# A change to a kernel

A Trainium2 kernel in raw Bass. Each change is traced through the code before it is run; then its result is given, and at the end why.

## The inputs

From the reference program:

~~~python
D_MODEL = 1024
BATCH = 1
SEQ = 512
DEPTH = 1
DEC_BATCH = 8
DEC_SEQ = 4
PAST_LEN = 256
PAGE_SIZE = 128
HEAD_DIM = 64
H_A = 6
H_B = 6
C_GROUPS = 4
C_GROUP_DIM = 64
W_A = H_A * HEAD_DIM
W_B = H_B * HEAD_DIM
W_C = C_GROUPS * C_GROUP_DIM
MIX_WIDTH = W_A + W_B + W_C
IN_WIDTH = 3 * W_A + 3 * W_B + 2 * W_C
MOBA_BLOCK = 256
MOBA_TOPK = 3
MOBA_QBLOCK = 64
SB_QBLOCK = 128
CHUNK = 128
D_FF = 4 * D_MODEL
DEEPNORM_ALPHA = (2 * DEPTH) ** 0.25
DEEPNORM_BETA = (8 * DEPTH) ** -0.25
LN_EPS = 1e-5
kernel_name = 'hymba_moba_stickbreak_gmlp_deepnorm_step'
_drawn_inputs = setup_inputs
def setup_inputs(seed: int = 0) -> dict:
    key = jax.random.key(seed)
    ks = jax.random.split(key, 24)
    n_pages = PAST_LEN // PAGE_SIZE
    n_used = DEC_BATCH * n_pages
    n_pool = n_used + n_used // 4
    f32 = jnp.float32
    nrm = lambda k, shape, s: jax.random.normal(k, shape, f32) * s
    cshape = (DEPTH, n_pool, PAGE_SIZE, H_A, HEAD_DIM)
    cshape_b = (DEPTH, n_pool, PAGE_SIZE, H_B, HEAD_DIM)
    page_table = jax.random.permutation(ks[6], n_pool)[:n_used].astype(jnp.int32).reshape(DEC_BATCH, n_pages)
    w_in = nrm(ks[7], (DEPTH, D_MODEL, IN_WIDTH), D_MODEL ** -0.5)
    col = jnp.arange(IN_WIDTH)
    is_value = ((col >= 2 * W_A) & (col < 3 * W_A)) | ((col >= 3 * W_A + 2 * W_B) & (col < 3 * W_A + 3 * W_B))
    w_in = w_in * jnp.where(is_value, DEEPNORM_BETA, 1.0).astype(f32)
    return {
        'x_prompt': nrm(ks[0], (BATCH, SEQ, D_MODEL), 1.0),
        'x_sample': nrm(ks[1], (DEC_BATCH, DEC_SEQ, D_MODEL), 1.0),
        'cache_k_a': nrm(ks[2], cshape, 1.0),
        'cache_v_a': nrm(ks[3], cshape, 1.0),
        'cache_k_b': nrm(ks[4], cshape_b, 1.0),
        'cache_v_b': nrm(ks[5], cshape_b, 1.0),
        'page_table': page_table,
        'ln_in_g': 1.0 + nrm(ks[8], (D_MODEL,), 0.02),
        'ln_in_b': nrm(ks[9], (D_MODEL,), 0.02),
        'w_in': w_in,
        'w_out': nrm(ks[10], (DEPTH, MIX_WIDTH, D_MODEL), MIX_WIDTH ** -0.5 * DEEPNORM_BETA),
        'w_spatial': nrm(ks[11], (DEPTH, C_GROUPS, CHUNK, CHUNK), CHUNK ** -0.5),
        'b_spatial': 1.0 + nrm(ks[12], (DEPTH, C_GROUPS, CHUNK), 0.1),
        'ln_c_g': 1.0 + nrm(ks[13], (DEPTH, C_GROUPS, C_GROUP_DIM), 0.02),
        'ln_c_b': nrm(ks[14], (DEPTH, C_GROUPS, C_GROUP_DIM), 0.02),
        'ln1_g': 1.0 + nrm(ks[15], (DEPTH, D_MODEL), 0.02),
        'ln1_b': nrm(ks[16], (DEPTH, D_MODEL), 0.02),
        'w_ff1': nrm(ks[17], (DEPTH, D_MODEL, D_FF), D_MODEL ** -0.5 * DEEPNORM_BETA),
        'w_ff2': nrm(ks[18], (DEPTH, D_FF, D_MODEL), D_FF ** -0.5 * DEEPNORM_BETA),
        'ln2_g': 1.0 + nrm(ks[19], (DEPTH, D_MODEL), 0.02),
        'ln2_b': nrm(ks[20], (DEPTH, D_MODEL), 0.02),
    }
def setup_inputs(seed=0):
    import zlib
    import numpy as np
    out = dict(_drawn_inputs(seed))
    spreads = {}
    factors = {'b_spatial': 2.86,
     'ln_c_b': 2.917,
     'ln1_g': 7.824,
     'ln1_b': 7.8,
     'ln2_g': 8.055,
     'ln2_b': 8.361}
    for name, (base, spread) in spreads.items():
        noise = np.random.default_rng([zlib.crc32(name.encode()), seed]).standard_normal(out[name].shape)
        drawn = base * np.exp(spread * noise) if base else spread * noise
        out[name] = __import__('jax').numpy.asarray(drawn.astype(out[name].dtype))
    for name, factor in factors.items():
        out[name] = (out[name] * factor).astype(out[name].dtype)
    return out
~~~

## The kernel

This version passes the check below. Parts that the changes do not touch are left out, as marked.

~~~python
from contextlib import ExitStack
import numpy as np
from concourse import mybir
ALU = mybir.AluOpType
ACT = mybir.ActivationFunctionType
AX_X = mybir.AxisListType.X
F32 = mybir.dt.float32
F32R = mybir.dt.float32r
I32 = mybir.dt.int32
P = 128
D_MODEL = 1024
KT = D_MODEL // P
SEQ = 512
NB = 8
NQ = 4
NS = NB * NQ
T = SEQ + NS
QT = SEQ // P
CUT = NS + 2 * P
WIDE = (T - CUT, CUT)
SAMPLES, PROMPT = slice(0, NS), slice(NS, T)
HD = 64
H = 6
PAIRS = H // 2
W_ATT = H * HD
GROUPS = 4
W_C = GROUPS * HD
PAST = 256
PAGE = 128
PAGES = PAST // PAGE
# ... lines 31 to 37 left out
assert max(SEQ, PAST + NQ) <= 2 * MOBA_BLOCK and MOBA_TOPK >= 2
SLOPES = [0.25, 0.0625, 0.015625, 0.00390625, 0.5, 0.125]
NEG = -1e30
SK = PAST + NS
IN_UNITS = 22
OUT_UNITS = D_MODEL // P
FG = 4
NG = D_FF // (P * FG)
FF_UNITS = 2 * NG * FG
UNITS = IN_UNITS + OUT_UNITS + FF_UNITS
# ... lines 48 to 54 stand in the diff
Y_ORDER = (0, 1, QT, 2, 3)
def tile_cols(t):
    return SAMPLES if t == QT else slice(NS + P * t, NS + P * (t + 1))
def _pack(*sizes):
    at, out = 0, {}
    for name, cols in sizes:
        out[name] = (at, cols)
        at += cols
    return out, at
# ... lines 64 to 69 stand in the diff
                 k_a_sample, v_a_sample, k_b_sample, v_b_sample, v_c_sample):
    n_pool = cache_k_a.shape[0]
    key_pages = (cache_k_a, cache_k_b)
    value_pages = [c.rearrange("l n p h d -> (l n) p (h d)") for c in (cache_v_a, cache_v_b)]
    x_rows = [x_prompt[0, t * P:(t + 1) * P, :] for t in range(QT)]
# ... lines 75 to 80 left out
    with ExitStack() as ctx:
        def sb(name, shape, dt=F32, to=None):
            return (to or ctx).enter_context(nc.sbuf_tensor(name, shape, dt))
        def sem(name):
            return ctx.enter_context(nc.semaphore(name))
        cst = sb("cst", [P, CONSTS])
        h_hi = sb("h_hi", [P, KT, T], F32R)
        h_lo = sb("h_lo", [P, KT, T], F32R)
        m_hi = sb("m_hi", [P, KT, T], F32R)
        m_lo = sb("m_lo", [P, KT, T], F32R)
        w_raw = sb("w_raw", [P, STAGE, KT * P])
        w_hi = sb("w_hi", [P, RING, KT * P], F32R)
        w_lo = sb("w_lo", [P, RING, KT * P], F32R)
        lnp = sb("lnp", [P, 4, KT])
        eps = sb("eps", [P, 1])
        warm = sb("warm", [P, 1])
        qbd = [sb(f"qbd{y}", [P, NB, PAIRS, 32]) for y in range(2)]
        dist_r = sb("dist_r", [P, SEQ], F32R)
        sid_r = sb("sid_r", [P, H, P], F32R)
# ... lines 100 to 108 stand in the diff
        ph = ExitStack()
        xin = sb("xin", [P, QT + 1, D_MODEL], to=ph)
        x_n = sb("x_n", [P, KT, T], to=ph)
        dist = sb("dist", [P, SEQ], to=ph)
# ... lines 113 to 116 left out
        x_sh = sb("x_sh", [P, QT + 1], to=ph)
        ph.close()
        after_x = ExitStack()
        z_c = sb("z_c", [P, 4, T], to=after_x)
# ... lines 121 to 141 stand in the diff
        vsq = sb("vsq", [P, QT + 1, W_C], to=sa)
        v_s = sb("v_s", [P, 4, (QT + 1) * GROUPS], to=sa)
        lnc = sb("lnc", [P, 2, W_C], to=sa)
# ... lines 145 to 158 stand in the diff
        mean_b = sb("mean_b", [P, T], to=ff)
        sd_b = sb("sd_b", [P, T], to=ff)
        rstd_b = sb("rstd_b", [P, T], to=ff)
        sq = sb("sq", [P, KT, CUT], to=ff)
        r_sum = sb("r_sum", [P, T], to=ff)
        sq_sum = sb("sq_sum", [P, T], to=ff)
        relu = sb("relu", [P, FG, T], to=ff)
        hid = sb("hid", [P, 2, T], to=ff)
        wo = ExitStack()
        wo_hi = sb("wo_hi", [P, OUT_UNITS - RING, KT * P], F32R, to=wo)
        wo_lo = sb("wo_lo", [P, OUT_UNITS - RING, KT * P], F32R, to=wo)
# ... lines 170 to 178 left out
        acc = ctx.enter_context(nc.psum_tensor("acc", [P, 4, 512], F32))
        s_bank = [ctx.enter_context(nc.psum_tensor(f"s_bank{j}", [P, 512], F32)) for j in range(2)]
        t_bank = ctx.enter_context(nc.psum_tensor("t_bank", [P, 512], F32))
        o_bank = ctx.enter_context(nc.psum_tensor("o_bank", [P, 512], F32))
# ... lines 183 to 188 stand in the diff
        x_loaded = [sem(f"x_loaded{j}") for j in range(QT + 1)]
        const_loaded, const2_loaded, s_const_loaded = sem("const_loaded"), sem("const2_loaded"), sem("s_const_loaded")
        pages_loaded = sem("pages_loaded")
        x_stat = sem("x_stat")
# ... lines 193 to 202 left out
        hi_done, lo_done = sem("hi_done"), sem("lo_done")
# ... lines 204 to 211 left out
        kv_out = [sem(f"kv_out{j}") for j in range(2)]
        s_ready = sem("s_ready")
        row_maxed, max_ready = sem("row_maxed"), sem("max_ready")
        p_written = sem("p_written")
        rsum_inverted = sem("rsum_inverted")
        stick_left = sem("stick_left")
        p_scaled = sem("p_scaled")
        pt_ready, pt_read = sem("pt_ready"), sem("pt_read")
        o_ready = sem("o_ready")
        mhi_ready, m_ready = sem("mhi_ready"), sem("m_ready")
        gelu_done = sem("gelu_done")
        vt_ready, vt_read = sem("vt_ready"), sem("vt_read")
        vt_zero, wbd_zero = sem("vt_zero"), sem("wbd_zero")
        v_steps, v_sq = sem("v_steps"), sem("v_sq")
        g_loaded, wsp_ready = sem("g_loaded"), sem("wsp_ready")
        mix_ready = sem("mix_ready")
# ... lines 228 to 234 stand in the diff
        s_stick_left = sem("s_stick_left")
        s_scaled = sem("s_scaled")
        s_probs_turned, s_probs_copied = sem("s_probs_turned"), sem("s_probs_copied")
        s_values_done = sem("s_values_done")
# ... lines 239 to 264 left out
        def xt_banks(k):
            a, b = ((acc[:, 2, :], acc[:, 3, :]), (t_bank[:, :], o_bank[:, :]))[k % 2]
            return a[:, 0:SEQ], b[:, 0:NS]
        def out_bank(q):
            return acc[:, (q + 2) % 4, 0:WIDE[OUT_ORDER[q][0]]]
        def item(n):
            i, s = divmod(n, 8)
            return i, s, s // 2, s % 2, P * (s // 2 + 1)
        OWN = (slice(0, HD), slice(HD, P))
        Q_PARTS = (slice(0, 2 * P), slice(2 * P, SEQ))
# ... lines 275 to 278 left out
        def y_banks(o):
            return ((s_bank[0][:, :], s_bank[1][:, :]), (t_bank[:, :], o_bank[:, :]),
                    (acc[:, 2, :], acc[:, 3, :]))[o % 3]
        def last_bank(q):
            return acc[:, q % (4 if q < KT else 2), 0:WIDE[1 - q // KT]]
        TURNS = [(0, 0), (0, 1), (1, 0), (1, 1), (2, 0), (2, 1), (3, 0), (4, 0), (3, 1), (4, 1)]
# ... lines 285 to 291 stand in the diff
        MLP_HEAD = [("up", 0), ("up", 1), ("down", 0)]
        MLP_BODY = [("up", 2), ("down", 1), ("up", 3), ("down", 2)]
        MLP_ROUNDS = (NG - 2) // 2
        MLP_TAIL = [("last", NG - 1)]
        UPS, DOWNS = FG, KT
        FF0 = IN_UNITS + OUT_UNITS
        def act_reads(n):
            return min(n, IN_UNITS)
        def dve_reads(n):
            return min(n, IN_UNITS) + 2 * max(0, n - IN_UNITS)
        OUT_ORDER = [(0, m) for m in range(RING)] + [(1, 0)] + [(0, m) for m in range(RING, KT)] \
# ... lines 303 to 320 left out
        def _(sp):
            at, n = CONST["ident"]
            for t in X_ORDER[:2]:
                sp.dma_start(x_rows_sb(t), x_rows[t]).then_inc(x_loaded[t], 16)
            sp.dma_start(cst[:, at:at + n], consts[:, at:at + n]).then_inc(const_loaded, 16)
            sp.dma_start(lnp[:, :, :], ln_cols).then_inc(const_loaded, 16)
            for t in X_ORDER[2:]:
                sp.dma_start(x_rows_sb(t), x_rows[t]).then_inc(x_loaded[t], 16)
            def load_unit(u, slot, count):
                if count is not None:
                    sp.wait_ge(lo_done, count)
                sp.dma_start(w_raw[:, slot, :], weights[u]).then_inc(w_loaded[slot], 16)
            def load_first(u):
                load_unit(u, u % STAGE, u - STAGE + 1 if u >= STAGE else None)
            def load_keys(n):
# ... lines 336 to 342 stand in the diff
            sp.dma_start(dist[:, :], consts[:, CONSTS:CONSTS + SEQ]).then_inc(const2_loaded, 16)
# ... lines 344 to 350 stand in the diff
            for n in range(2):
                load_keys(n)
            for u in range(8, IN_UNITS + 1):
                load_first(u)
            sp.wait_ge(p_written, 8 * (2 * PAIRS - 1))
            sp.wait_ge(kv_turned, 3 * (2 * PAIRS - 1))
            sp.wait_ge(z_copied, 2 * PAIRS - 1)
            for n in range(2, 4):
# ... lines 359 to 387 stand in the diff
                for j in range(FG):
                    load_unit(c["unit"] + j, (FF0 + j) % STAGE, c["unit"] + (j - STAGE + 1))
            mlp(sp, segment)
            for j, row in enumerate((ln2_g, ln2_b)):
                sp.dma_start(ln2[:, j, :], row.to_broadcast([P, D_MODEL])).then_inc(ln2_loaded, 16)
            def store(o, j, done, count):
                t = Y_ORDER[o]
                dst = y_prompt[0, P * t:P * (t + 1), :] if t < QT else y_sample.rearrange("b t d -> (b t) d")
                sp.wait_ge(done, count)
                sp.dma_start(dst[:, 512 * j:512 * (j + 1)],
# ... lines 398 to 405 left out
            sp.wait_ge(y_written, 16 * 2 * (QT + 1))
            for j in range(2):
                sp.wait_ge(kv_out[j], 16 * 6)
            sp.wait_ge(samples_written, 16 * 5)
        @block.gpsimd
        def _(pool):
            def lo_part(slot, stage, u):
                pool.wait_ge(hi_done, u + 1)
                pool.tensor_tensor(w_lo[:, slot, :], w_raw[:, stage, :],
                                   w_hi[:, slot, :].bitcast(F32), ALU.subtract).then_inc(lo_done, 1)
# ... lines 416 to 433 left out
            def keep_samples(i):
                y, p = divmod(i, PAIRS)
# ... lines 436 to 439 left out
                for h in range(2):
                    r = slice(HD * h, HD * (h + 1))
                    pool.tensor_copy(qbd[y][r, :, p, 8 * p + NQ * h:8 * p + NQ * (h + 1)],
                                     z_q[i % 2][r, SAMPLES].rearrange("d (b q) -> d b q", q=NQ)).then_inc(q_copied, 1)
                    pool.wait_ge(q_copied, 2 * i + h + 1)
                pool.tensor_copy(k_new[y][:, p, :], z_kv[i % 2][:, 0, SAMPLES]).then_inc(z_copied, 1)
# ... lines 446 to 452 stand in the diff
                if u >= 7 and (u - 7) % 3 == 0 and (u - 7) // 3 < 6:
                    pool.wait_ge(lo_done, u + 1)
                    keep_samples((u - 7) // 3)
            pool.wait_ge(m_ready, 6)
            pool.wait_ge(kv_out[0], 16 * 6)
            pool.wait_ge(kv_out[1], 16 * 6)
# ... lines 459 to 461 left out
            for g in range(GROUPS):
                j, g2 = divmod(g, 2)
# ... lines 464 to 466 left out
            for b in range(NB):
                pool.dma_start(wbd[NQ * b:NQ * (b + 1), :, NQ * b:NQ * (b + 1)],
                               w_spatial[0:NQ, :, 0:NQ]).then_inc(g_loaded, 16)
            pool.wait_ge(g_loaded, 16 * (3 + GROUPS + NB))
# ... lines 471 to 473 left out
            for u in range(IN_UNITS + RING, FF0):
                pool.wait_ge(hi_done, u + 1)
                pool.tensor_tensor(wo_lo[:, u - IN_UNITS - RING, :], w_raw[:, u % STAGE, :],
                                   wo_hi[:, u - IN_UNITS - RING, :].bitcast(F32), ALU.subtract).then_inc(lo_done, 1)
            for u in range(FF0, FF0 + RING):
                lo_part(u % RING, u % STAGE, u)
# ... lines 480 to 488 left out
            def segment(kind, par, prev, c):
# ... lines 490 to 492 left out
                for j in range(FG):
                    lo_part((FF0 + j) % RING, (FF0 + j) % STAGE, c["unit"] + j)
# ... lines 495 to 505 left out
        def _(act):
            def hi_part(slot, stage, u, used, loaded):
                if used is not None:
                    act.wait_ge(half_done, used)
                act.wait_ge(w_loaded[stage], loaded)
                act.activation(w_hi[:, slot, :], w_raw[:, stage, :], ACT.Copy).then_inc(hi_done, 1)
            def hi_unit(u):
                hi_part(u % RING, u % STAGE, u, 2 * (u - RING + 1) if u >= RING else None, 16 * (u // STAGE + 1))
            act.wait_ge(zeroed, 1)
            act.activation(warm[:, :], eps[:, :], ACT.Sqrt)
            for o in range(QT + 2):
# ... lines 517 to 524 left out
                elif o:
# ... lines 526 to 531 left out
            for k in range(1, KT, 2):
                act.wait_ge(xt_ready, k + 1)
                for dst, src in zip((PROMPT, SAMPLES), xt_banks(k)):
                    act.activation(x_n[:, k, dst], src, ACT.Identity, bias=lnp[:, 1, k:k + 1],
# ... lines 536 to 542 left out
            def read_half(u):
                i, j = divmod(u, 3)
                act.wait_ge(half_done, 2 * u + 1)
                src = acc[:, 0, 0:WIDE[0]]
                if u >= 18:
                    act.activation(z_c[:, C_TILE[u - 18], halves(0)], src, ACT.Copy).then_inc(acc_act, 1)
# ... lines 549 to 554 left out
                if j == 0:
                    act.activation(z_q[i % 2][:, halves(0)], src, ACT.Copy, scale=SCALE).then_inc(acc_act, 1)
                else:
                    act.activation(z_kv[i % 2][:, j - 1, halves(0)], src, ACT.Copy).then_inc(acc_act, 1)
            def stack_q_hi(i, part):
# ... lines 560 to 562 left out
                if i:
                    act.wait_ge(s_ready, 8 * (i - 1) + 4 * (part + 1))
                for h in range(2):
                    src = z_q[i % 2][OWN[h], NS + cols.start:NS + cols.stop]
                    for order in range(2):
                        act.activation(q_st[OWN[h ^ order], h, order, cols], src, ACT.Copy).then_inc(q_stack_hi, 1)
            def stack_k_hi(i):
                act.wait_ge(acc_act, 3 * i + 2)
                act.wait_ge(acc_dve, 3 * i + 2)
                for h in range(2):
                    act.activation(k_st(i)[OWN[h], h, :], z_kv[i % 2][OWN[h], 0, PROMPT], ACT.Copy).then_inc(k_stack_hi, 1)
            for u in range(3):
                read_half(u)
                hi_unit(u + RING)
# ... lines 577 to 579 left out
                elif u == 1:
                    stack_k_hi(0)
            def probs(n):
                i, s, t, h, L = item(n)
                b = n % 2
                if i < PAIRS:
                    act.wait_ge(max_ready, n + 1)
                else:
                    act.wait_ge(s_ready, n + 1)
                    act.wait_ge(p_scaled, n - 1)
                    act.activation(keep[:, b, 0:L], s_bank[b][:, 0:L], ACT.Sigmoid, scale=-1.0)
                if n >= 3:
                    act.wait_ge(pt_ready, n - 2)
                if i < PAIRS:
                    act.activation(prob[:, n % 3, 0:L], s_bank[b][:, 0:L], ACT.Exp, bias=nmx[:, b:b + 1],
                                   accum_out=rsum[:, b:b + 1]).then_inc(p_written, 1)
                else:
                    act.activation(prob[:, n % 3, 0:L], s_bank[b][:, 0:L], ACT.Sigmoid).then_inc(p_written, 1)
# ... lines 598 to 602 left out
            for n in range(ITEMS + 4):
                i, s = divmod(n, 8)
                if n < ITEMS:
                    probs(n)
                if n < ITEMS and s < 2:
                    act.wait_ge(kv_turned, 3 * i + s + 1)
                    if i >= 2:
                        act.wait_ge(kv_out[i % 2], 32 * (i // 2))
                    y, p = divmod(i, PAIRS)
                    dst = (k_tok, v_tok)[s][i % 2]
                    act.activation(dst[:, :, :], acc[:, 3, :], ACT.Copy).then_inc(kv_act, 1)
                    act.wait_ge(kv_act, 2 * i + s + 1)
                    act.dma_start(kv_prompt[y][s][:, :, P * p:P * (p + 1)], dst[:, :, :]).then_inc(kv_out[i % 2], 16)
                if 2 <= n < ITEMS + 2:
# ... lines 617 to 620 left out
                if n == ITEMS + 1:
# ... lines 622 to 624 left out
                if n < ITEMS:
# ... lines 626 to 629 left out
                    if s in (2, 5, 7):
                        u = 3 * (i + 1) + (2, 5, 7).index(s)
                        hi_unit(u + RING)
                    if i + 1 < 2 * PAIRS and s == 4:
# ... lines 634 to 638 left out
            def s_softmax(g):
# ... lines 640 to 645 left out
                else:
                    act.wait_ge(s_scores_done, g + 1)
                    act.wait_ge(s_scaled, g)
                    act.activation(s_keep[:, :], t_bank[:, 0:SK], ACT.Sigmoid, scale=-1.0)
                    act.activation(s_prob[:, :], t_bank[:, 0:SK], ACT.Sigmoid).then_inc(s_probs_written, 1)
            act.wait_ge(m_ready, 6)
# ... lines 652 to 657 left out
            act.wait_ge(acc_act, IN_UNITS)
            act.wait_ge(acc_dve, IN_UNITS)
# ... lines 660 to 665 left out
            for gi in range(1, 5):
                g = gi - 1
                y, grp = divmod(g, 2)
                act.wait_ge(s_probs_turned, g + 1)
                act.activation(s_pt[:, 0:2, :], o_bank[:, 0:2 * P], ACT.Copy).then_inc(s_probs_copied, 1)
                act.activation(s_pt[0:NS, 2, :], o_bank[0:NS, 2 * P:3 * P], ACT.Copy).then_inc(s_probs_copied, 1)
# ... lines 672 to 685 left out
                act.activation(m_hi[:, 3 * y:3 * y + 3, 16 * grp:16 * (grp + 1)],
                               s_bank[1][:, 0:48].rearrange("p (t c) -> p t c", c=16), ACT.Copy).then_inc(s_hi_done, 1)
# ... lines 688 to 693 left out
            for u in range(IN_UNITS + RING, FF0):
                act.wait_ge(w_loaded[u % STAGE], 16 * (u // STAGE + 1))
                act.activation(wo_hi[:, u - IN_UNITS - RING, :], w_raw[:, u % STAGE, :], ACT.Copy).then_inc(hi_done, 1)
# ... lines 697 to 702 left out
            def mean_copy(hf):
                act.wait_ge(mean_ready, hf + 1)
                act.activation(mean_b[:, halves(hf)], s_bank[hf][:, 0:WIDE[hf]], ACT.Copy).then_inc(mean_copied, 1)
# ... lines 706 to 767 left out
        def _(dve):
# ... lines 769 to 806 left out
            def read_half(u):
                i, j = divmod(u, 3)
                dve.wait_ge(half_done, 2 * u + 2)
                src = acc[:, 1, 0:WIDE[1]]
                if u >= 18:
                    dve.tensor_copy(z_c[:, C_TILE[u - 18], halves(1)], src).then_inc(acc_dve, 1)
# ... lines 813 to 818 left out
                if j == 0:
                    dve.tensor_scalar(z_q[i % 2][:, halves(1)], src, SCALE, None, ALU.mult).then_inc(acc_dve, 1)
                else:
                    dve.tensor_copy(z_kv[i % 2][:, j - 1, halves(1)], src).then_inc(acc_dve, 1)
# ... lines 823 to 842 left out
            def row_max(n):
                i, s, t, h, L = item(n)
                b = n % 2
                dve.wait_ge(s_ready, n + 1)
                dve.tensor_reduce(mx[:, b:b + 1], s_bank[b][:, 0:L], AX_X, ALU.max).then_inc(row_maxed, 1)
                dve.wait_ge(row_maxed, n + 1)
                dve.tensor_scalar(nmx[:, b:b + 1], mx[:, b:b + 1], -1.0, None, ALU.mult).then_inc(max_ready, 1)
            def normalise(n):
                i, s, t, h, L = item(n)
                b = n % 2
                dve.wait_ge(p_written, n + 1)
                dve.reciprocal(rinv[:, b:b + 1], rsum[:, b:b + 1]).then_inc(rsum_inverted, 1)
                dve.wait_ge(rsum_inverted, n + 1)
                dve.tensor_scalar(prob[:, n % 3, 0:L], prob[:, n % 3, 0:L], rinv[:, b:b + 1], None,
                                  ALU.mult).then_inc(p_scaled, 1)
            def stick(n):
                i, s, t, h, L = item(n)
                b = n % 2
                dve.wait_ge(p_written, n + 1)
# ... lines 862 to 864 left out
                dve.wait_ge(stick_left, n - 8 * PAIRS + 1)
                dve.tensor_tensor(prob[:, n % 3, 0:L - 1], prob[:, n % 3, 0:L - 1], left[:, b, 1:L],
                                  ALU.mult).then_inc(p_scaled, 1)
            dve.wait_ge(const2_loaded, 32)
            for n in range(ITEMS + 4):
# ... lines 870 to 881 left out
                if i >= 1 and s == 3:
                    dve.wait_ge(mhi_ready, i)
                    dve.tensor_tensor(m_lo[:, i - 1, PROMPT], o_bank[:, :], m_hi[:, i - 1, PROMPT].bitcast(F32),
                                      ALU.subtract).then_inc(m_ready, 1)
# ... lines 886 to 894 left out
            dve.wait_ge(kv_out[0], 16 * 6)
            dve.wait_ge(kv_out[1], 16 * 6)
# ... lines 897 to 900 left out
            def s_max(g):
                dve.wait_ge(s_scores_done, g + 1)
                at = 4 * g
                dve.tensor_reduce(s_stats[:, at:at + 1], t_bank[:, 0:SK], AX_X, ALU.max).then_inc(s_maxed, 1)
# ... lines 905 to 934 left out
            def mix(j, cols, src, at, parts, width):
# ... lines 936 to 939 left out
                dve.tensor_tensor(tj, src.rearrange("p (c t) -> p c t", t=width), row, ALU.add).then_inc(mix_steps, 1)
                dve.wait_ge(mix_steps, done + 1)
                dve.tensor_tensor(z_c[:, j, cols], z_c[:, j, cols], tmp[:, at:at + n], ALU.mult).then_inc(mix_steps, 1)
            def mix_rest(count, cols):
                dve.wait_ge(mix_hi, count)
                dve.tensor_tensor(m_lo[:, 6:8, cols], z_c[:, 0:2, cols], m_hi[:, 6:8, cols].bitcast(F32),
                                  ALU.subtract).then_inc(mix_lo, 1)
            for gi in range(1, 5):
                g = gi - 1
                y, grp = divmod(g, 2)
# ... lines 950 to 956 left out
                dve.wait_ge(s_values_done, g + 1)
# ... lines 958 to 965 left out
                if gi == 1:
                    dve.wait_ge(g_loaded, 16 * (3 + GROUPS + NB))
# ... lines 968 to 1007 left out
            for q, (hf, m) in enumerate(OUT_ORDER):
# ... lines 1009 to 1012 left out
                dve.wait_ge(half_done, 2 * IN_UNITS + q + 1)
                dve.scalar_tensor_tensor(res[:, m, halves(hf)], res[:, m, halves(hf)], ALPHA,
                                         out_bank(q), ALU.mult, ALU.add).then_inc(acc_dve, 1)
                dve.wait_ge(acc_dve, IN_UNITS + q + 1)
# ... lines 1017 to 1078 left out
            def segment(kind, par, prev, c):
# ... lines 1080 to 1097 left out
                elif kind == "up":
                    for j in range(UPS):
# ... lines 1100 to 1105 left out
                        up_tile(j, par, slice(0, T), hid_squared, done, hid_hi_done, done).then_inc(hid_lo_done, 1)
# ... lines 1107 to 1154 left out
        def _(pe):
# ... lines 1156 to 1174 left out
            def product(wh, wl, slot, cols, hi, lo, ks, out, hf, part=slice(None)):
                work = [(k, pas) for k in range(len(ks)) for pas in range(3)]
                for k, pas in work[part]:
# ... lines 1178 to 1180 left out
                    mm = pe.matmul(out, w[:, slot, cols(k)], x[:, ks[k], halves(hf)],
# ... lines 1182 to 1186 left out
            def in_unit(u, c):
                if c == 0:
                    pe.wait_ge(lo_done, u + 1)
# ... lines 1190 to 1194 left out
                product(w_hi, w_lo, u % RING, cols, h_hi, h_lo, range(KT), acc[:, hf, 0:WIDE[hf]], hf,
# ... lines 1196 to 1206 left out
            def scores(n):
                i, s, t, h, L = item(n)
                b = n % 2
                if n >= 2:
                    pe.wait_ge(p_written, n - 1)
# ... lines 1212 to 1217 left out
                out = s_bank[b]
                q = q_st[:, h, :, P * t:P * (t + 1)]
                k = k_st(i)[:, h, 0:L]
                if i < PAIRS:
                    pe.matmul(out[:, 0:L], sid_r[:, 2 * i + h, :], dist_r[:, SEQ - L:SEQ], start=True, stop=False)
                    pe.matmul(out[:, 0:L], q[:, 0, :], k, start=False, stop=False)
                    pe.matmul(out[:, 0:L], q[:, 1, :], k, start=False, stop=True).then_inc(s_ready, 1)
                else:
                    pe.matmul(out[:, 0:L], q[:, 0, :], k, start=True, stop=False)
                    pe.matmul(out[:, 0:L], q[:, 1, :], k, start=False, stop=False)
                    pe.matmul(out[:, L - P:L], id_r[:, :], below_r[:, :], start=False, stop=True).then_inc(s_ready, 1)
            def turn_probs(n):
                i, s, t, h, L = item(n)
                pe.wait_ge(p_scaled, n + 1)
# ... lines 1232 to 1236 left out
            def values(n):
                i, s, t, h, L = item(n)
                pe.wait_ge(pt_read, n + 1)
                if t == 0:
                    pe.wait_ge(kv_act, 2 * i + 2)
                    if i:
                        pe.wait_ge(m_ready, i)
                for kb in range(t + 1):
                    for hh in range(2):
                        r = slice(HD * hh, HD * (hh + 1))
                        mm = pe.matmul(o_bank[r, P * t:P * (t + 1)], v_tok[i % 2][:, kb, r],
                                       prob_t[hh][:, t * (t + 1) // 2 + kb, :], start=(kb == 0), stop=(kb == t))
                mm.then_inc(o_ready, 1)
            def turn_kv(i, s):
                src = z_kv[i % 2]
# ... lines 1252 to 1258 left out
                if s < 2:
                    for t in range(QT):
                        mm = pe.transpose(acc[:, 3, P * t:P * (t + 1)], src[:, s, tile_cols(t)], ident(P))
                else:
                    for w in range(2):
                        mm = pe.transpose(acc[0:NS, 3, P * w:P * (w + 1)], src[:, w, SAMPLES], ident(P))
                mm.then_inc(kv_turned, 1)
            fill = [(u, c) for u in range(3, IN_UNITS) for c in range(8)]
            for n in range(ITEMS + 4):
                i, s = divmod(n, 8)
                if n < ITEMS:
# ... lines 1270 to 1275 left out
                if 2 <= n < ITEMS + 2:
# ... lines 1277 to 1281 left out
                if n < ITEMS and s < 3:
# ... lines 1283 to 1285 left out
            def out_half(q, ks=range(KT)):
                hf, m = OUT_ORDER[q]
                if ks[0] == 0:
                    pe.wait_ge(lo_done, IN_UNITS + m + 1)
                    if q >= 4:
                        pe.wait_ge(acc_dve, IN_UNITS + q - 3)
                wh, wl, slot = (w_hi, w_lo, (IN_UNITS + m) % RING) if m < RING else (wo_hi, wo_lo, m - RING)
                product(wh, wl, slot, cols, m_hi, m_lo, range(KT), out_bank(q), hf,
# ... lines 1294 to 1297 left out
            def mean_step(hf):
                over_partitions(hf, s_bank[hf], r_sum, r_sums, mean_ready)
            def var_step(hf):
                over_partitions(hf, (t_bank, o_bank)[hf], sq_sum, sq_sums, var_ready)
            pe.wait_ge(m_ready, 2 * PAIRS - 1)
            out_half(0, range(0, 3))
            pe.wait_ge(m_ready, 2 * PAIRS)
            pe.wait_ge(gelu_done, 1)
            pe.wait_ge(acc_act, IN_UNITS)
            pe.wait_ge(acc_dve, IN_UNITS)
            for t in range(QT):
                for ct in range(2):
                    mm = pe.transpose(acc[:, t // 2, W_C * (t % 2) + P * ct:W_C * (t % 2) + P * (ct + 1)],
                                      z_c[:, 2 + ct, tile_cols(t)], ident(P))
            mm.then_inc(vt_ready, 1)
# ... lines 1313 to 1319 stand in the diff
                if gi:
                    pe.wait_ge(s_probs_written, gi)
                pe.matmul(t_bank[:, 0:SK], id_r[:, :], sb_r[:, gi, :], start=True, stop=False)
                for new in range(2):
                    for p in range(PAIRS):
                        for b4 in range(4):
                            out = t_bank[32 * b4:32 * (b4 + 1), slice(PAST, SK) if new else slice(0, PAST)]
                            keys = k_new[y][:, p, :] if new else keys_of(4 * gi + b4)[:, :, p, :]
                            mm = pe.matmul(out, qbd[y][:, 4 * grp + b4, p, :], keys, start=False,
                                           stop=(new == 1 and p == PAIRS - 1), tile_position=(0, 32 * b4))
                mm.then_inc(s_scores_done, 1)
            def turn_s_probs(g):
# ... lines 1332 to 1338 left out
                pe.transpose(o_bank[0:NS, 2 * P:3 * P], s_prob[:, 2 * P:SK], ident(P)).then_inc(s_probs_turned, 1)
            def s_values(g):
                y = g // 2
                pe.wait_ge(s_probs_copied, 2 * (g + 1))
                if g:
                    pe.wait_ge(s_own_masked, g)
# ... lines 1345 to 1354 stand in the diff
                                           stop=True, tile_position=(0, 32 * b4))
                mm.then_inc(s_values_done, 1)
            def s_pick(g):
                pe.wait_ge(s_own_masked, g + 1)
# ... lines 1359 to 1362 left out
                for p in range(PAIRS):
                    mm = pe.matmul(s_bank[1][:, 16 * p:16 * (p + 1)], s_own[:, P * p:P * (p + 1)], c_("s_pick"),
# ... lines 1365 to 1376 left out
            def mix_samples():
                pe.wait_ge(s_lo_done, 3)
                for j in range(2):
                    for g2 in range(2):
                        g = 2 * j + g2
                        mm = pe.matmul(s_bank[1][HD * g2:HD * (g2 + 1), 64 + NS * j:64 + NS * (j + 1)],
# ... lines 1383 to 1420 left out
            def up_half(j, hf, part=slice(None)):
                product(w_hi, w_lo, (FF0 + j) % RING, cols, h_hi, h_lo, range(KT),
                        acc[:, 2 * (j % 2) + hf, 0:WIDE[hf]], hf, part)
            def down_half(j, mj, par, out, hf):
                product(w_hi, w_lo, (FF0 + j) % RING, lambda f: slice(2 * P * f + P * mj, 2 * P * f + P * (mj + 1)),
                        m_hi, m_lo, [FG * par + f for f in range(FG)], out, hf)
            def segment(kind, par, prev, c):
                first = (0, 2) if prev == "down" else (1, 1)
                if kind == "up" and prev is None:
                    for hf in range(2):
                        for j in range(UPS):
                            if hf == 0:
                                pe.wait_ge(lo_done, c["unit"] + j + 1)
# ... lines 1434 to 1444 left out
                            elif hf == 1 and j == 1:
                                pass
                            elif hf == 0 and j == 2:
# ... lines 1448 to 1452 left out
                elif kind == "up":
                    for j in range(UPS):
                        pe.wait_ge(lo_done, c["unit"] + (j + 1))
# ... lines 1456 to 1460 left out
                elif kind == "down":
                    pe.wait_ge(hid_lo_done, (c["down"] + 1) * FG)
                    for j in range(FG):
                        pe.wait_ge(lo_done, c["unit"] + (j + 1))
# ... lines 1465 to 1471 left out
                else:
                    pe.wait_ge(hid_lo_done, (c["down"] + 1) * FG)
                    for q in range(2 * DOWNS):
                        hf, m = 1 - q // DOWNS, q % DOWNS
                        if q < DOWNS and m % 2 == 0:
                            pe.wait_ge(lo_done, c["unit"] + m // 2 + 1)
# ... lines 1478 to 1507 left out
def constants():
    c = np.zeros((P, CONSTS + SEQ), np.float32)
    s = np.zeros((P, S_CONSTS), np.float32)
    def put(name, a):
        to, where = (c, CONST) if name in CONST else (s, S_CONST)
        at, n = where[name]
        to[:a.shape[0], at:at + n] = a
    i = np.arange(P)[:, None]
    put("ident", np.eye(P))
    j = np.arange(SEQ)[None, :] - (SEQ - P)
# ... lines 1518 to 1524 left out
    key = np.arange(SK)[None, :]
    new = key - PAST
    rel = new % NQ - q
    for grp in range(2):
        at = np.arange(grp * SK, (grp + 1) * SK)
        own = (new >= 0) & (new // NQ == 4 * grp + b)
        for name, a in (("s_bias", np.where(key < PAST, slope * (new - q), np.where(own & (rel <= 0), slope * rel, NEG))),
                        ("s_neg", np.where((key < PAST) | (own & (rel < 0)), 0.0, NEG))):
            s[:, S_CONST[name][0] + at] = a
    put("mean", np.full((P, P), 1.0 / D_MODEL))
    put("s_head", (np.arange(W_ATT)[None, :] // HD == h))
# ... lines 1536 to 1541 left out
    def columns(w, at, n=P):
# ... lines 1543 to 1598 left out
~~~

## The check

Each version is built for the chip and then run in the instruction-level simulator with its race detector on. The run must end, and the outputs must be finite and agree with the reference within bounds. A version can fail by a data race, a semaphore race, a deadlock, NaN or inf, wrong values, a read of memory that it has not written, or a refusal by the build. The simulator fills memory that was never written with NaN and refuses most reads of bytes that still belong to an earlier tile. The race detector takes semaphore waits and drains, with what follows from them, as order. Queue order serves between TensorE's matmuls and transposes, except in the row-tile case below; on another engine it does not order a compute instruction's write after an earlier compute instruction's read, whatever the distance. It also counts as data races, when nothing orders them, two engines on one PSUM bank and 32-partition quadrant, reads included; two matmuls from different row tiles of one tiling mode into one bank and quadrant; and two Pool instructions in which different Q7 cores both read or both write the same 16 partitions, the cores being counted from each operand's start partition. A wait on an engine's compute instruction covers its earlier compute instructions. Most reads of SBUF or PSUM bytes last written under another tensor's name are refused, padding included.

## Change 1, to the kernel above

~~~diff
--- before.py
+++ after.py
@@ -48,7 +48,10 @@
 STAGE = 2
 RING = 4
 ITEMS = 2 * PAIRS * QT * 2
-K_RING = 7
+K_RING = 8
+K_EARLY = 2
+K_SLOT = (*range(8), 2, 3, 4, 5, 6, 7, 2, 3)
+V_IN_KEYS = {(1, 2): 0, (1, 3): 1, (3, 0): 0, (3, 1): 1, (3, 2): 4, (3, 3): 5}
 DVE_CENTRES = 4
 X_ORDER = (QT, *range(QT))
 C_TILE = (2, 3, 0, 1)
@@ -64,6 +67,7 @@
 CONST, CONSTS = _pack(("ident", P), ("below_neg", P), ("upto", P), ("mean", P))
 S_CONST, S_CONSTS = _pack(("s_bias", 2 * SK), ("s_neg", 2 * SK), ("s_head", W_ATT),
                           ("s_pick", 16), ("s_chunk", NS))
+S_ROWS = 4 * SK
 def hybrid_layer(nc, x_prompt, x_sample, weights, cache_k_a, cache_v_a, cache_k_b, cache_v_b,
                  page_table, ln_cols, w_spatial, b_spatial, lnc_g, lnc_b, ln2_g, ln2_b, consts, s_consts,
                  y_prompt, y_sample, k_a_prompt, v_a_prompt, k_b_prompt, v_b_prompt,
@@ -100,9 +104,10 @@
         id_r = sb("id_r", [P, P], F32R)
         below_r = sb("below_r", [P, P], F32R)
         early = ExitStack()
-        s_cst = sb("s_cst", [P, S_CONSTS], to=early)
+        s_rows = sb("s_rows", [P, S_ROWS], to=early)
+        k_t0 = sb("k_t0", [P, K_EARLY, PAGES, PAIRS, PAGE], to=early)
+        s_cst = sb("s_cst", [P, S_CONSTS - S_ROWS], to=early)
         sb_r = sb("sb_r", [P, 4, SK], F32R, to=early)
-        k_t0 = sb("k_t0", [P, 2, PAGES, PAIRS, PAGE], to=early)
         ptab = sb("ptab", [1, NB * PAGES], I32, to=early)
         early.close()
         res = sb("res", [P, KT, T])
@@ -121,21 +126,24 @@
         k_new = [sb(f"k_new{y}", [P, PAIRS, NS], to=after_x) for y in range(2)]
         kv_new = [sb(f"kv_new{y}", [NS, 2, W_ATT], to=after_x) for y in range(2)]
         pr = ExitStack()
-        k_tok = [sb(f"k_tok{j}", [P, QT, P], to=pr) for j in range(2)]
-        v_tok = [sb(f"v_tok{j}", [P, QT, P], to=pr) for j in range(2)]
-        z_q1 = sb("z_q1", [P, T], to=pr)
-        keep = sb("keep", [P, 2, SEQ], to=pr)
-        left = sb("left", [P, 2, SEQ], to=pr)
+        k_tok1 = sb("k_tok1", [P, QT, P], to=pr)
+        v_tok1 = sb("v_tok1", [P, QT, P], to=pr)
         prob = sb("prob", [P, 3, SEQ], to=pr)
         prob_t = [sb(f"prob_t{h}", [P, QT * (QT + 1) // 2, P], to=pr) for h in range(2)]
         mx = sb("mx", [P, 2], to=pr)
         nmx = sb("nmx", [P, 2], to=pr)
         rsum = sb("rsum", [P, 2], to=pr)
         rinv = sb("rinv", [P, 2], to=pr)
+        k_tok0 = sb("k_tok0", [P, QT, P], to=pr)
+        v_tok0 = sb("v_tok0", [P, QT, P], to=pr)
+        keep = sb("keep", [P, 2, SEQ], to=pr)
+        left = sb("left", [P, 2, SEQ], to=pr)
+        z_kv0 = sb("z_kv0", [P, 2, T], to=pr)
         z_q0 = sb("z_q0", [P, T], to=pr)
-        z_q = [z_q0, z_q1]
-        z_kv = [sb(f"z_kv{j}", [P, 2, T], to=pr) for j in range(2)]
+        z_q1 = sb("z_q1", [P, T], to=pr)
+        z_kv1 = sb("z_kv1", [P, 2, T], to=pr)
         q_st = sb("q_st", [P, 2, 2, SEQ], F32R, to=pr)
+        k_tok, v_tok, z_q, z_kv = (k_tok0, k_tok1), (v_tok0, v_tok1), (z_q0, z_q1), (z_kv0, z_kv1)
         pr.close()
         sa = ExitStack()
         vt = sb("vt", [P, QT + 1, W_C], to=sa)
@@ -145,14 +153,16 @@
         wsp = sb("wsp", [P, GROUPS, CHUNK], to=sa)
         wbd = sb("wbd", [NS, GROUPS, NS], to=sa)
         bsp = sb("bsp", [P, 2, CHUNK], to=sa)
-        v_pg = sb("v_pg", [P, 4, PAGES, W_ATT], to=sa)
         s_keep = sb("s_keep", [P, SK], to=sa)
         s_left = sb("s_left", [P, SK], to=sa)
         s_prob = sb("s_prob", [P, SK], to=sa)
         s_pt = sb("s_pt", [P, 3, P], to=sa)
         s_own = sb("s_own", [P, W_ATT], to=sa)
         s_stats = sb("s_stats", [P, 8], to=sa)
-        k_t = sb("k_t", [P, K_RING - 2, PAGES, PAIRS, PAGE], to=sa)
+        after_left = sb("after_left", [P, 208], to=sa)
+        v_pg = sb("v_pg", [P, 3, PAGES, W_ATT], to=sa)
+        k_t = sb("k_t", [P, K_RING - K_EARLY, PAGES, PAIRS, PAGE], to=sa)
+        v_pg0 = sb("v_pg0", [P, PAGES, W_ATT], to=sa)
         sa.close()
         after_x.close()
         ff = ExitStack()
@@ -183,6 +193,10 @@
         def c_(name, r=P, lo=0, hi=None):
             where, t = (CONST, cst) if name in CONST else (S_CONST, s_cst)
             at, n = where[name]
+            if t is s_cst and at < S_ROWS:
+                t = s_rows
+            elif t is s_cst:
+                at -= S_ROWS
             return t[0:r, at + lo:at + (n if hi is None else hi)]
         def ident(r):
             return c_("ident", r, 0, r)
@@ -228,7 +242,7 @@
         mix_steps = sem("mix_steps")
         mix_hi, mix_lo = sem("mix_hi"), sem("mix_lo")
         kp_loaded = [sem(f"kp_loaded{j}") for j in range(K_RING)]
-        vp_loaded = [sem(f"vp_loaded{j}") for j in range(4)]
+        vp_loaded = [sem(f"vp_loaded{j}") for j in range(8)]
         s_scores_done = sem("s_scores_done")
         s_maxed, s_max_negated = sem("s_maxed"), sem("s_max_negated")
         s_probs_written = sem("s_probs_written")
@@ -285,7 +299,18 @@
         def turned(o, j):
             return TURNS.index((o, j)) + 1
         def keys_of(n):
-            return k_t0[:, n % K_RING] if n % K_RING < 2 else k_t[:, n % K_RING - 2]
+            slot = K_SLOT[n]
+            return k_t0[:, slot] if slot < K_EARLY else k_t[:, slot - K_EARLY]
+        def keys_sem(n):
+            return kp_loaded[K_SLOT[n]], 16 * PAGES * (K_SLOT[:n].count(K_SLOT[n]) + 1)
+        def values_of(gi, b4, pg):
+            if (gi, b4) in V_IN_KEYS:
+                return keys_of(V_IN_KEYS[gi, b4])[:, pg].rearrange("p c k -> p (c k)")
+            if gi == 1:
+                return w_raw[:, b4, W_ATT * pg:W_ATT * (pg + 1)]
+            return v_pg[:, b4 - 1, pg, :] if b4 else v_pg0[:, pg, :]
+        def values_sem(gi, b4):
+            return vp_loaded[4 * (gi % 2) + b4], 16 * PAGES * (gi // 2 + 1)
         def halves(hf):
             return (slice(CUT, T), slice(0, CUT))[hf]
         block = ctx.enter_context(nc.Block())
@@ -336,7 +361,7 @@
                 y, b = divmod(n, NB)
                 for pg in range(PAGES):
                     sp.dma_start(keys_of(n)[:, pg],
-                                 key_pages[y][pages[PAGES * b + pg]]).then_inc(kp_loaded[n % K_RING], 16)
+                                 key_pages[y][pages[PAGES * b + pg]]).then_inc(keys_sem(n)[0], 16)
             for u in range(STAGE):
                 load_first(u)
             sp.dma_start(cst[:, at + n:CONSTS], consts[:, at + n:CONSTS]).then_inc(const2_loaded, 16)
@@ -344,7 +369,8 @@
             sp.dma_start(ptab[:, :], page_table.rearrange("(a b) p -> a (b p)", a=1)).then_inc(pages_loaded, 16)
             for u in range(STAGE, 8):
                 load_first(u)
-            sp.dma_start(s_cst[:, :], s_consts).then_inc(s_const_loaded, 16)
+            sp.dma_start(s_cst[:, :], s_consts[:, S_ROWS:]).then_inc(s_const_loaded, 16)
+            sp.dma_start(s_rows[:, :], s_consts[:, 0:S_ROWS]).then_inc(s_const_loaded, 16)
             sp.wait_ge(pages_loaded, 16)
             pages = [sp.value_load(ptab[0:1, n:n + 1], min_val=0, max_val=n_pool - 1)
                      for n in range(NB * PAGES)]
@@ -359,29 +385,43 @@
                 load_keys(n)
             for u in range(IN_UNITS + 1, IN_UNITS + RING):
                 load_first(u)
-            sp.wait_ge(p_written, ITEMS)
+            def load_values(gi, b4):
+                for pg in range(PAGES):
+                    y, grp = divmod(gi, 2)
+                    sp.dma_start(values_of(gi, b4, pg),
+                                 value_pages[y][pages[PAGES * (4 * grp + b4) + pg]]).then_inc(values_sem(gi, b4)[0], 16)
+            sp.wait_ge(s_ready, ITEMS)
             sp.wait_ge(kv_turned, 3 * 2 * PAIRS)
             sp.wait_ge(z_copied, 2 * PAIRS)
             for n in range(4, K_RING):
                 load_keys(n)
-            sp.wait_ge(m_ready, 6)
+            load_values(0, 0)
+            sp.wait_ge(p_scaled, ITEMS)
             sp.wait_ge(kv_out[0], 16 * 6)
-            sp.wait_ge(kv_out[1], 16 * 6)
-            loaded = K_RING
-            for gi in range(4):
-                y, grp = divmod(gi, 2)
-                if gi:
-                    sp.wait_ge(s_values_done, gi)
-                for b4 in range(4):
-                    for pg in range(PAGES):
-                        src = value_pages[y][pages[PAGES * (4 * grp + b4) + pg]]
-                        sp.dma_start(v_pg[:, b4, pg, :], src).then_inc(vp_loaded[b4], 16)
-                ahead = min(2 * NB, 4 * gi + 12)
-                for n in range(loaded, ahead):
-                    if n >= K_RING:
-                        sp.wait_ge(s_scores_done, (n - K_RING) // 4 + 1)
-                    load_keys(n)
-                loaded = max(loaded, ahead)
+            for b4 in range(1, 4):
+                load_values(0, b4)
+            sp.wait_ge(lo_done, IN_UNITS + RING)
+            load_values(1, 0)
+            load_values(1, 1)
+            sp.wait_ge(s_scores_done, 1)
+            load_values(1, 2)
+            load_values(1, 3)
+            for n in (8, 9):
+                load_keys(n)
+            sp.wait_ge(s_scores_done, 2)
+            for n in (10, 11, 12, 13):
+                load_keys(n)
+            sp.wait_ge(s_values_done, 1)
+            for b4 in range(4):
+                load_values(2, b4)
+            sp.wait_ge(s_scores_done, 3)
+            for n in (14, 15):
+                load_keys(n)
+            load_values(3, 2)
+            load_values(3, 3)
+            sp.wait_ge(s_values_done, 2)
+            load_values(3, 0)
+            load_values(3, 1)
             for u in range(IN_UNITS + RING, FF0):
                 load_first(u)
             def segment(kind, par, prev, c):
@@ -446,7 +486,7 @@
             for u in range(4, IN_UNITS + RING):
                 lo_part(u % RING, u % STAGE, u)
                 if u in (10, 12):
-                    pool.wait_ge(s_const_loaded, 16)
+                    pool.wait_ge(s_const_loaded, 32)
                     a = 2 * ((u - 10) // 2)
                     src = c_("s_bias" if a == 0 else "s_neg")
                     pool.tensor_copy(sb_r[:, a:a + 2, :], src.rearrange("p (g k) -> p g k", k=SK)).then_inc(sb_ready, 1)
@@ -1313,7 +1353,7 @@
             def s_scores(gi):
                 y, grp = divmod(gi, 2)
                 for n in range(4 * gi, 4 * gi + 4):
-                    pe.wait_ge(kp_loaded[n % K_RING], 16 * PAGES * (n // K_RING + 1))
+                    pe.wait_ge(*keys_sem(n))
                 if gi == 0:
                     pe.wait_ge(sb_ready, 2)
                     pe.wait_ge(z_copied, 2 * PAIRS)
@@ -1345,10 +1385,10 @@
                 for pg in range(PAGES + 1):
                     for b4 in range(4):
                         if pg == 0:
-                            pe.wait_ge(vp_loaded[b4], 16 * PAGES * (g + 1))
+                            pe.wait_ge(*values_sem(g, b4))
                         r = slice(32 * b4, 32 * (b4 + 1))
                         if pg < PAGES:
-                            pe.matmul(s_bank[0][r, 0:W_ATT], s_pt[:, pg, r], v_pg[:, b4, pg, :], start=(pg == 0),
+                            pe.matmul(s_bank[0][r, 0:W_ATT], s_pt[:, pg, r], values_of(g, b4, pg), start=(pg == 0),
                                       stop=False, tile_position=(0, 32 * b4))
                         else:
                             mm = pe.matmul(s_bank[0][r, 0:W_ATT], s_pt[0:NS, 2, r], kv_new[y][:, 1, :], start=False,
~~~

### Trace

1. Hunks in order.
 - Constants: `K_RING` 7 to 8, with new `K_EARLY`, `K_SLOT` and `V_IN_KEYS`.
 - `S_ROWS = 4 * SK` = 1152.
 - Early region: `s_cst` is split into `s_rows` and `s_cst`; `k_t0` moves.
 - `pr` order changes: `k_tok0`, `v_tok0`, `keep`, `left` and the `z_*` tensors move.
 - `sa`: `after_left`, a 3-slot `v_pg`, a 6-slot `k_t` and `v_pg0`.
 - `c_` selects `s_rows` or `s_cst`.
 - `vp_loaded` grows from 4 to 8 semaphores.
 - Helpers: `keys_of` is rewritten; `keys_sem`, `values_of`, `values_sem` are new.
 - SP: two constant loads and a new key/value load sequence.
 - Pool: wait on `s_const_loaded` becomes 32.
 - PE: waits through `keys_sem` and `values_sem`, and reads `values_of`.

2. Constants. `s_bias` is at 0 and `s_neg` at 576, both below 1152, so they go to `s_rows`. `s_head` is at 1152, which becomes column 0 of the 432-wide `s_cst`. Two DMAs give 32 on `s_const_loaded`, and Pool waits for 32, so no partial count passes. PE reaches the constants through `sb_ready`, and DVE through `s_scores_done`. The early region is 4608+6144+1728+4608+64 = 17152 bytes, under `res` at 17408. When `res` is first written is left out.

3. `pr` offsets in bytes, taken without padding.
 - `k_tok1` 0, `v_tok1` 2048, `prob` 4096, `prob_t` 10240 to 20480, four 8-byte statistics to 20512.
 - `k_tok0` to 22560, `v_tok0` to 24608, `keep` to 28704, `left` to 32800.
 - `z_kv0` to 37152, `z_q0` to 39328, `z_q1` to 41504, `z_kv1` to 45856, `q_st` to 54048.

 `sa` offsets: `s_stats` ends at 22752, `after_left` at 23584, `v_pg` at 32800, `k_t` at 51232, `v_pg0` at 54304. `v_pg` ends exactly where `left` ends, so the spacer fits. Growth is 256 bytes.

4. Keys 2 and 3 (slots 2 and 3, 32800 to 38944) cover `z_kv0` and part of `z_q0`. Do readers of pair 4 remain? `p_written` 40 implies scores(39), which needs the stacks of pair 4. `kv_turned` 15 covers the turns of pairs 0 to 4, and `z_copied` 5 the sample copies. This closes.

5. Keys 4 to 7 and `load_values(0, 0)` cover `z_q1`, `z_kv1` and `q_st`. `sp.wait_ge(s_ready, ITEMS)` means scores(47) has finished reading `q_st`. `kv_turned` 18 and `z_copied` 6 finish the z buffers. The shorter wait than `p_written` suffices because `keep` and `left` lie below 32800.

6. `load_values(0, 1..3)` writes 23584 to 32800: the tail of `v_tok0`, then `keep` and `left`. `p_scaled` 48 follows the last stick. It also follows scores(47) on PE, which queues after values(39), the last reader of `v_tok0`. `kv_out[0]` 96 covers its store. Dropping `m_ready` and `kv_out[1]` loses nothing here, since `k_tok1`, `v_tok1` and `prob_t` lie under buffers that SP does not load; Pool and DVE keep both `kv_out` waits.

7. Values (1,0) and (1,1) go into `w_raw` slots 0 and 1, columns 0 to 768 of 1024. `lo_done` 26 covers units up to 25, and Pool's read follows ACT's. The next load, unit 26, comes after `s_values_done` 2, so values(1) has read them. The name `w_raw` is the same for writer and reader. This closes.

8. Key ring. n=8,9 take slots 2,3 after `s_scores_done` 1. n=10..13 take slots 4 to 7 after 2. n=14,15 take slots 2,3 after 3. `keys_sem` gives 32, then 64 for n=8, and 96 for n=14. Each later increment follows a scores step that already passed the earlier wait. Slots 0 and 1 take (1,2),(1,3) after `s_scores_done` 1, and (3,0),(3,1) after `s_values_done` 2. (3,2),(3,3) take slots 4 and 5, last read as n=10,11 by scores(2), which `s_scores_done` 3 covers. The bytes are safe.

9. Value semaphores: `vp_loaded[4 * (gi % 2) + b4]`. Group 2 reuses 0 to 3 after `s_values_done` 1, so values(0) has passed its waits at 32. Group 3 reuses 4 to 7. For b4=0,1 the loads follow `s_values_done` 2, which closes them. For b4=2,3 the printed order is `s_scores_done, 3`, then keys 14 and 15, then `load_values(3, 2)` and `load_values(3, 3)`, and only then `s_values_done, 2`.

10. Does `s_scores_done` 3 imply that values(1) passed `vp_loaded[6] >= 32`? That depends on whether PE issues scores(2) before values(1). The PE loop is left out. The printed waits point to scores first: besides its keys, `s_scores` for gi > 0 waits only `s_probs_written` gi, it works in `t_bank`, and ACT and DVE loop over `gi in range(1, 5)` with `g = gi - 1`. SP's placing of `s_values_done` 2 after `s_scores_done` 3 would be idle under the other order.

11. With scores first, the increments of (3,2) on `vp_loaded[6]` may arrive while values(1) still waits for 32. SP has waited on nothing that itself waited on `vp_loaded[6]`: `s_scores_done` 3 involves key semaphores, and `s_values_done` 1 only `vp_loaded[0..3]`. Keys 8 and 9 were issued after (1,2), but the Trainium skill's DMA page states that completion is not FIFO per issuing engine, and that two in-flight DMAs sharing a semaphore can satisfy a wait early. Whether 32 can then be met by a mixture of (1,2) and (3,2) is the doubt here. The same doubt holds for `vp_loaded[7]`.

12. Deadlock. Group 1's loads need `lo_done` 26 and `s_scores_done` 1. Scores(0) needs only keys 0 to 3, `sb_ready` and the sample copies. Of the loads, values(0) waits only for those of group 0. Scores(2) needs keys 8 to 11, which are issued after `s_scores_done` 2. No cycle appears.

13. Weighing. The addresses, names and key slots close. The standing doubt is the reuse of `vp_loaded[6]` and `vp_loaded[7]` by group 3 before values(1) is known to have waited. It rests on the unseen PE order that the other lines indicate. The forecast is a semaphore race on those two; if values(1) precedes scores(2), the version should pass.

Verdict before the run: it fails with a semaphore race (chance of passing: 32 in 100).

### Result

The version failed with a data race.

~~~text
RaceCondition: Single-core race (core 0)
WRITE(left) without proper synchronization with prior op WRITE(k_t) that updates kp_loaded2 to 16, but this WRITE only waited on kp_loaded2 >= 0. The prior op is SDMA packets on HWDGE queue of SP (qSPDynamicHW) engines 0,1,2,3,4,5,6,7,8,9,10,11,12,13,14,15 (#39 on engine 0).
Prior Instruction I-280 :  SP DMACopy out=[dt.float32@k_t_set:[[4608, 128], [1, 384]], R64[SP_bcreg0_lo:SP_bcreg0_hi]] in=[dt.float32@cache_k_a_set:R[SP_tmp_278][[384, 128], [1, 384]], R64[SP_bcreg0_lo:SP_bcreg0_hi]] queue=qSPDynamicHW mode=Copy oob_is_err=True cce_op=AluOpType.bypass single_packet=False ant_dge_precooked=True  update:S[kp_loaded2]+=16
Current Instruction I-2500 : DVE TensorScalarPtr wait:S[p_written]>=40 out=[dt.float32@left_set+1023:[[1024, 128], [-1, 512]]] in=[dt.float32@keep_set+1023:[[1024, 128], [-1, 512]], 1, dt.float32@keep_set+1023:[[1024, 128], [-1, 512]]] op0=AluOpType.mult reverse0=False op1=AluOpType.min reverse1=False apply_transpose=False is_tensor_scalar_addr=False is_scalar_tensor_tensor=True is_tensor_tensor_scan=True negate_second_output=False  update:S[stick_left]++1
~~~

## Trying a fix

The current instruction is DVE's `stick`, waiting `p_written` 40 and writing `left` backwards from column 1023. The prior one is SP's load of slot 2 of `k_t`, which `load_keys(2)` issues once `p_written` reaches 40. Step 3 packed the tensors without padding. If each is padded to 32 bytes, `mx`, `nmx`, `rsum` and `rinv` take 128 bytes instead of 32, so `left` ends at 32896, while every `sa` size is already a multiple of 32 and `k_t` starts at 32800. The added `after_left` is therefore 96 bytes, or 24 floats, short. Widening it to 232 moves `v_pg` and `k_t` together and keeps the early key loads; a later wait would not. Separately, step 11's likely reuse of `vp_loaded[6]` and `vp_loaded[7]` is closed by putting `s_values_done` 2 before `load_values(3, 2)`.

~~~diff
--- before.py
+++ after.py
@@ -160,5 +160,5 @@
         s_own = sb("s_own", [P, W_ATT], to=sa)
         s_stats = sb("s_stats", [P, 8], to=sa)
-        after_left = sb("after_left", [P, 208], to=sa)
+        after_left = sb("after_left", [P, 232], to=sa)
         v_pg = sb("v_pg", [P, 3, PAGES, W_ATT], to=sa)
         k_t = sb("k_t", [P, K_RING - K_EARLY, PAGES, PAIRS, PAGE], to=sa)
@@ -418,7 +418,7 @@
             for n in (14, 15):
                 load_keys(n)
+            sp.wait_ge(s_values_done, 2)
             load_values(3, 2)
             load_values(3, 3)
-            sp.wait_ge(s_values_done, 2)
             load_values(3, 0)
             load_values(3, 1)
~~~

`k_t` now starts at 32896, where `left` ends, and slots 2 and 3 end at 39040, inside `z_q0`. `sa` grows to 54400 bytes; the printed tensors then reach 212544 of about 212,800 bytes. The moved wait already preceded (3,0), so it adds no cycle. What remains is a left-out allocation or access, perhaps of `res` over the reordered early region, which the first message may have hidden. Chance of passing: 84 in 100.

The patched version passed the check.

The run confirms the spacer: the race is gone, though the patched version was not run on a chip. Widening `after_left` alone cures the overlap and keeps the early loads. The moved `s_values_done` wait guesses at the left-out PE order, was not tested alone and gives up early issue of (3,2) and (3,3). "slot 2 of `k_t`" is loose indexing: ring slot 2 is `k_t[:, 0]`.

## Why change 1 failed

The deciding rule is that the allocator here starts each SBUF tensor at a multiple of 32 bytes per partition. The message shows the overlap itself, which the printed shapes without any rounding would not give. The figure of 32 is not in the message, but the spacer that passed was sized by it. The first 24 floats of `k_t` were `left[:, 1, 488:512]`. Before the change placement protected them, as `left` lay far below `k_t`. A chip would be harmed: by the code, `stick(47)` writes those floats well after key 2 was issued and before `s_scores` can read it (not run).

The trace in hindsight. Step 3 went wrong. It took the offsets "without padding", found that "`v_pg` ends exactly where `left` ends" and concluded that "the spacer fits". With zero slack, four 8-byte tensors decided the case. All `pr` and `sa` shapes are printed. In the failing version `pr` ends at 54144, so growth is 160 bytes, not 256.

Step 4 then asked only about `z_kv0` and `z_q0` for keys 2 and 3, and missed the tail of `left`. Step 5's "`keep` and `left` lie below 32800" is false for the same reason, though its key loads start at 38944 and are not harmed. Step 13's "The addresses, names and key slots close" fell with them; step 8 concerns later reloads, which come after the last `stick`. Step 12 places keys 8 and 9 after `s_scores_done` 2, while SP issues them after `s_scores_done` 1; that adds no cycle.

The forecast fault on `vp_loaded[6]` and `vp_loaded[7]` is not what the check reported. Step 10 inferred the PE order from neighbouring waits, and the printed lines do not settle it. The patched version moved the wait together with the spacer, so its pass does not show whether that race existed.

To carry over. When a change overlays two lists of SBUF tensors with a spacer sized to meet an exact boundary, add both lists with each tensor rounded up to 32 bytes per partition, small statistics first. Then check the wait in front of a load against the tensor just below its boundary as well.
